# A change to a kernel

A Trainium2 kernel in raw Bass. Each change is traced through the code before it is run; then its result is given, and at the end why.

## The inputs

From the reference program:

~~~python
D_MODEL = 1024
BATCH = 1
SEQ = 256
DEPTH = 1
CHUNK = 64
N_HEADS_A = 4
HEAD_DIM_A = 64
WIDTH_A = N_HEADS_A * 2 * HEAD_DIM_A
Q_BLOCK = 128
N_HEADS_B = 8
HEAD_DIM_B = 64
WIDTH_B = N_HEADS_B * HEAD_DIM_B
N_PREV_CHUNKS = 8
REL_CLIP = 128
IN_COLS = 3 * WIDTH_A + 3 * WIDTH_B + 2 * D_MODEL
N_EXPERTS = 32
TOP_K = 4
D_FF = 1024
SWIGLU_ALPHA = 1.702
SWIGLU_LIMIT = 7.0
EXPERT_BLOCK = 128
DEEPNORM_ALPHA = (2 * DEPTH) ** 0.25
DEEPNORM_BETA = (8 * DEPTH) ** -0.25
LN_EPS = 1e-5
DEPTH_2 = 2
CONV_DIM = D_MODEL // 2
CONV_WIDTH = 3
HG_HEADS = 4
HG_DK = 128
HG_DV = (D_MODEL // 2) // HG_HEADS
HG_FDIM = HG_HEADS * HG_DK
HG_WIDTH = HG_HEADS * HG_DV
SB_HEADS = 16
SB_HEAD_DIM = D_MODEL // SB_HEADS
SB_WIDTH = SB_HEADS * SB_HEAD_DIM
D_FF_2 = 4 * D_MODEL
N_EVEN = (DEPTH_2 + 1) // 2
N_ODD = DEPTH_2 // 2
AB_IN = 3 * CONV_DIM + 2 * HG_FDIM + 2 * HG_WIDTH
AB_MIX = CONV_DIM + HG_WIDTH
EPS = 1e-6
_drawn_inputs = setup_inputs
def setup_inputs(seed=0):
    out = dict(first_inputs(seed))
    for name, value in second_inputs(seed + 1).items():
        if name != "x":
            out[name + "_2"] = value
    return out
def setup_inputs(seed=0):
    import zlib
    import numpy as np
    out = dict(_drawn_inputs(seed))
    spreads = {}
    factors = {'b_gate': 8.0,
     'lambda_q1': 24.707,
     'lambda_k1': 3.845,
     'lambda_q2': 4.682,
     'lambda_k2': 6.963,
     'subln_w': 5.234,
     'rel_bias': 8.0,
     'w_branch_b': 2.9,
     'b_router': 8.0,
     'b_exp_in': 8.0,
     'b_exp_out': 8.0,
     'norm_mix_2': 4.687,
     'norm_mlp_2': 23.16,
     'hg_norm_2': 64.0,
     'lb_logits_2': 7.597,
     'q_norm_2': 200.0,
     'k_norm_2': 200.0,
     'w_qkv_2': 8.0,
     'w_out_c_2': 8.0}
    for name, (base, spread) in spreads.items():
        noise = np.random.default_rng([zlib.crc32(name.encode()), seed]).standard_normal(out[name].shape)
        drawn = base * np.exp(spread * noise) if base else spread * noise
        out[name] = __import__('jax').numpy.asarray(drawn.astype(out[name].dtype))
    for name, factor in factors.items():
        out[name] = (out[name] * factor).astype(out[name].dtype)
    return out
~~~

## The kernel

This version passes the check below. Parts that the changes do not touch are left out, as marked.

~~~python
import math
from contextlib import ExitStack
import concourse.bass as bass
import concourse.mybir as mybir
F32 = mybir.dt.float32
F32R = mybir.dt.float32r
I32 = mybir.dt.int32
ALU = mybir.AluOpType
ACT = mybir.ActivationFunctionType
AX = mybir.AxisListType.X
ds = bass.ds
P = 128
D = 1024
S = 256
TT = S // P
KT = D // P
COLS = 512
# ... lines 18 to 22 left out
EPS_LN = 1e-5
EPS_RMS = 1e-6
SCALE = 64 ** -0.5
HA, DA = 4, 64
# ... lines 27 to 31 left out
E = 32
# ... lines 33 to 35 left out
class Core:
# ... lines 37 to 43 left out
    def sem(self, name):
        return self.ctx.enter_context(self.nc.semaphore(name))
class Stream:
    def __init__(self, c, name, slots):
        self.slots = slots
        self.arrived = [c.sem(f"{name}arrived{s}") for s in range(len(slots))]
        self.used = c.sem(name + "used")
# ... lines 51 to 56 left out
def make_experts(c):
# ... lines 58 to 71 left out
    halves = c.sb("moe_halves", [P, RING, BIG_CHUNK], ctx=c.moe)
# ... lines 73 to 82 left out
def make(nc, ctx, dram):
    c = Core(nc, ctx, dram)
    c.ident = c.sb("ident", [P, P])
# ... lines 86 to 92 left out
    c.mv = c.sb("mv", [P, TT, 2])
    c.rv = c.sb("rv", [P, TT])
    c.rs = c.sb("rs", [P, TT])
    c.spill = c.sb("spill", [1, PASSES * E + 1], I32)
    c.psum = ctx.enter_context(nc.psum_tensor("banks", [P, 8, COLS], F32))
    c.bank = [c.psum[:, b, :] for b in range(8)]
    c.arrived = [c.sem(f"arrived{s}") for s in range(RING)]
    c.high_ready = c.sem("high_ready")
    c.low_ready = c.sem("low_ready")
    c.used = c.sem("used")
    c.rv_ready = c.sem("rv_ready")
    c.rs_ready = c.sem("rs_ready")
    c.turned = c.sem("turned")
    c.xh_ready = c.sem("xh_ready")
    c.xl_ready = c.sem("xl_ready")
    c.vec_step = c.sem("vec_step")
# ... lines 109 to 118 left out
    c.mod_kept = c.sem("mod_kept")
    c.norm_loaded = c.sem("norm_loaded2")
    return c
def load_chunk(c, sp, n, slot, src, whole=False):
    if not isinstance(n, int) or n >= RING:
        sp.wait_ge(c.used if whole else c.low_ready, n - RING + 1)
    sp.dma_start(c.raw[:, slot], src).then_inc(c.arrived[slot], 16)
def split_high(c, act, n, lap, slot):
    act.wait_ge(c.arrived[slot], lap * 16)
    if not isinstance(n, int) or n >= RING:
        act.wait_ge(c.used, n - RING + 1)
    act.activation(c.wh[:, slot], c.raw[:, slot], ACT.Copy).then_inc(c.high_ready, 1)
# ... lines 131 to 134 left out
def multiply_last(c, pe, n, slot, k0, banks, xh=None, xl=None, long=False):
    xh, xl = xh or c.xth, xl or c.xtl
    pe.wait_ge(c.low_ready, n + 1)
    for m in range(len(banks)):
        toks = slice(m * P, m * P + P)
        for k in range(CK):
            for j, (x, w) in enumerate(((xh, c.wh), (xh, c.wl), (xl, c.wh))):
                mm = pe.matmul(banks[m][:, :], x[:, k0 + k, toks], w[:, slot, k], start=False,
                               stop=k == CK - 1 and j == 2, skip_group_check=long)
        if m < len(banks) - 1:
            mm.then_inc(c.tile_used, 1)
    mm.then_inc(c.used, 1)
def multiply_rows(c, pe, n, slot, k0, banks, first, last, xh=None, xl=None, long=False, turn=None):
    xh, xl = xh or c.xth, xl or c.xtl
    pe.wait_ge(c.low_ready, n + 1)
    for k in range(CK):
        if turn is not None and k % 2 == 0:
            pe.wait_ge(c.xl_ready, turn + (k0 + k) // 2 + 1)
        for m in range(len(banks)):
            toks = slice(m * P, m * P + P)
            for j, (x, w) in enumerate(((xh, c.wh), (xh, c.wl), (xl, c.wh))):
                mm = pe.matmul(banks[m][:, :], x[:, k0 + k, toks], w[:, slot, k],
                               start=first and k == 0 and j == 0, stop=last and k == CK - 1 and j == 2,
                               skip_group_check=long)
    mm.then_inc(c.used, 1)
def multiply_tile(c, pe, n, slot, k0, bank, m, first, done):
    pe.wait_ge(c.low_ready, n + 1)
    toks = slice(m * P, m * P + P)
    for k in range(CK):
        for j, (x, w) in enumerate(((c.xth, c.wh), (c.xth, c.wl), (c.xtl, c.wh))):
            mm = pe.matmul(bank[:, :], x[:, k0 + k, toks], w[:, slot, k], start=first and k == 0 and j == 0,
                           stop=k == CK - 1 and j == 2, skip_group_check=True)
    mm.then_inc(done, 1)
def multiply_cols(c, pe, n, slot, k0, banks, first, last, xh=None, xl=None, turn=None):
    xh, xl = xh or c.xth, xl or c.xtl
    pe.wait_ge(c.low_ready, n + 1)
    for k in range(CK):
        if turn is not None and k % 2 == 0:
            pe.wait_ge(c.xl_ready, turn + (k0 + k) // 2 + 1)
        for b in range(COLS // P):
            out = banks[b // 2][:, (b % 2) * S:(b % 2) * S + S]
            cols = slice(b * P, b * P + P)
            for j, (w, x) in enumerate(((c.wh, xh), (c.wh, xl), (c.wl, xh))):
                mm = pe.matmul(out, w[:, slot, k, cols], x[:, k0 + k, :],
                               start=first and k == 0 and j == 0 and b % 2 == 0,
                               stop=last and k == CK - 1 and j == 2, skip_group_check=True)
    mm.then_inc(c.used, 1)
def linked(c, dve, ins):
    c.chain += 1
    ins.then_inc(c.vec_step, 1)
    dve.wait_ge(c.vec_step, c.chain)
def root_act(c, act, v):
    act.wait_ge(c.rv_ready, v + 1)
    act.activation(c.rs[:, :], c.rv[:, :], ACT.Sqrt).then_inc(c.rs_ready, 1)
def layer_norm_dve(c, dve, v, x, gain, shift):
# ... lines 190 to 197 left out
    dve.reciprocal(c.rv[:, :], c.rv[:, :]).then_inc(c.rv_ready, 1)
    for m in range(TT):
        last = dve.scalar_tensor_tensor(x[:, m], x[:, m], c.mv[:, m, 0:1], gain, ALU.subtract, ALU.mult)
    linked(c, dve, last)
    dve.wait_ge(c.rs_ready, v + 1)
    for m in range(TT):
        last = dve.scalar_tensor_tensor(x[:, m], x[:, m], c.rs[:, m:m + 1], shift, ALU.mult, ALU.add)
# ... lines 205 to 219 left out
def turn_act(c, act, v, banks, kt=KT, at=0):
    for b in range(kt // 2):
        act.wait_ge(c.turned, v + b + 1)
        act.activation(c.xth[:, at + 2 * b:at + 2 * b + 2, :], banks[b][:, :].rearrange("p (k s) -> p k s", k=2),
                       ACT.Copy).then_inc(c.xh_ready, 1)
# ... lines 225 to 227 left out
        part = slice(at + 2 * b, at + 2 * b + 2)
# ... lines 229 to 236 left out
        self.layer, self.first, self.count, self.bank = layer, first, count, bank
        self.chunks = PANEL * count
        self.W = c.chunk
# ... lines 240 to 243 left out
        self.rows = rows
# ... lines 245 to 249 left out
def ada_source(c, layer, j):
    return rows_cols(c.dram["ada_w_2"][layer], j % 2 * 512, j // 2 * COLS)
GROUP = 32
def mod_chunk(c, pe, part, j):
# ... lines 254 to 256 left out
    pe.wait_ge(c.arrived[n % RING], (n // RING + 1) * 16)
    mod_product(c, pe, part, j, c.raw[:, n % RING]).then_inc(c.used, 1)
def mod_product(c, pe, part, j, rows):
    p, h = j // PANEL, j % PANEL
    for k in range(CK):
        mm = pe.matmul(c.bank[part.bank][k * GROUP:k * GROUP + GROUP, :],
                       c.silu[:, h * CK + k, PANELS - 1 - p:PANELS - 1 - p + GROUP],
                       rows[:, k], start=j == 0,
                       stop=j == part.chunks - 1, skip_group_check=True)
    return mm
# ... lines 267 to 273 left out
def mod_passed(c, eng, split_ready, part):
    eng.wait_ge(c.used, part.W + part.chunks - part.early)
    eng.sem_inc(split_ready, part.chunks - part.early)
# ... lines 277 to 280 left out
def mod_bias_dve(c, dve, part):
    dve.wait_ge(c.folded, part.number)
    dve.wait_ge(part.loaded, 16)
    dve.tensor_tensor(part.rows, c.bank[part.bank][0:part.count, :], part.rows, ALU.add).then_inc(part.done, 1)
# ... lines 285 to 297 left out
def mod_store_act(c, act, part):
    act.wait_ge(part.done, 1)
    row = part.layer * PANELS + part.first
    act.dma_start(c.mod_rows[row:row + part.count, :], part.rows).then_inc(c.mod_stored, 16)
# ... lines 302 to 306 left out
def phase_in(c):
    nc, d = c.nc, c.dram
    W = c.chunk
    panels = 10
    after = panels * 2
# ... lines 312 to 340 left out
    with ExitStack() as local, nc.Block() as block:
# ... lines 342 to 349 left out
        def _(sp):
# ... lines 351 to 359 left out
            for n in range(LOADED):
                if n == 1:
                    sp.wait_ge(norm_loaded, 32)
                if n == 2:
                    sp.wait_ge(c.rs_ready, 1)
# ... lines 365 to 380 left out
        def _(pool):
            pool.memset(c.ident[:, :], 0.0).then_inc(ident_step, 1)
# ... lines 383 to 418 left out
            pool.sem_inc(c.bias_ready, 1)
# ... lines 420 to 422 left out
            pool.sem_inc(c.bias_ready, 1)
# ... lines 424 to 449 left out
        def _(dve):
# ... lines 451 to 459 left out
            dve.reciprocal(c.rv[:, :], c.rv[:, :]).then_inc(c.rv_ready, 1)
            dve.wait_ge(norm_loaded, 32)
            for m in range(TT):
                linked(c, dve, dve.scalar_tensor_tensor(c.x[:, m], c.x[:, m], c.mv[:, m, 0:1], gain[:, :],
                                                        ALU.subtract, ALU.mult))
                if m == 0:
                    dve.wait_ge(c.rs_ready, 1)
# ... lines 467 to 508 left out
            dve.sem_inc(gates_ready, 1)
# ... lines 510 to 531 left out
def phase_attend(c):
# ... lines 533 to 549 left out
    with ExitStack() as local:
# ... lines 551 to 559 left out
        ss = c.sb("ss", [P, TT, HA], ctx=local)
        part = c.first_part = ModPart(c, 0, 0, FIRST_MOD, 7, c.va[0:FIRST_MOD, 0, :], a[:, 0].rearrange("p j s -> p (j s)"), "mod0a_")
        W, after = part.W, part.chunks
# ... lines 563 to 573 left out
        def _(pe):
            def scores(u):
# ... lines 576 to 579 left out
                for j in range(2):
                    half = slice(j * 64, j * 64 + 64)
                    out = c.bank[2 * (u % 2) + j][:, 0:S]
                    mm = pe.matmul(out, qk[half, 0, h, m * P:m * P + P], qk[half, 1, h, :],
                                   start=True, stop=True)
                mm.then_inc(scored, 1)
# ... lines 586 to 594 left out
            def mix(u):
# ... lines 596 to 599 left out
                for j in range(1 if u < diff else 2):
                    for k in range(TT):
                        wt = at[:, u % 2, (2 * j + k) * P:(2 * j + k) * P + P]
                        if u < diff:
                            mm = pe.matmul(c.bank[6][:, 0:P], wt, c.va[:, k, h * P:h * P + P],
                                           start=k == 0, stop=k == 1)
                        else:
                            v0 = (2 * h + j) * 64
                            mm = pe.matmul(c.bank[6][:, j * 64:j * 64 + 64], wt, c.vb[:, k, v0:v0 + 64],
                                           start=k == 0, stop=k == 1)
                mm.then_inc(mixed, 1)
# ... lines 611 to 632 left out
        def _(act):
# ... lines 634 to 636 left out
            def exps(u):
                act.wait_ge(maxed, u + 1)
                for j in range(2):
                    x = act.activation(e[:, u % 2, j], s[:, u % 2, j], ACT.Exp, bias=nmax[:, u % 2, j:j + 1],
                                       accum_out=total[:, u % 2, j:j + 1])
                x.then_inc(exped, 1)
            def key(u):
# ... lines 644 to 647 left out
                act.activation(at[:, u % 2, 0:w], c.bank[4 + u % 2][:, 0:w], ACT.Copy).then_inc(keyed, 1)
            for u in range(units + 1):
                if u < units:
                    exps(u)
                if u == units - 1:
                    act.sem_inc(c.high_ready, part.chunks)
                    split_high(c, act, W + after, (W + after) // RING + 1, after % RING)
                if u == units:
                    act.wait_ge(sub_rv, 1)
                    act.activation(ss[:, :, :], ss[:, :, :], ACT.Sqrt).then_inc(sub_rs, 1)
# ... lines 658 to 665 left out
        def _(dve):
            dve.wait_ge(c.bias_ready, 1)
            def bias(u):
# ... lines 669 to 700 left out
            def norm_a(step):
# ... lines 702 to 705 left out
                elif step == 2:
                    linked(c, dve, dve.tensor_scalar(ss[:, :, :], ss[:, :, :], 1.0 / 128, EPS_LN, ALU.mult, ALU.add))
                    dve.reciprocal(ss[:, :, :], ss[:, :, :]).then_inc(sub_rv, 1)
# ... lines 709 to 712 left out
            for u in range(units + 2):
# ... lines 714 to 717 left out
                if u == units + 1:
                    dve.sem_inc(c.low_ready, part.chunks)
# ... lines 720 to 742 left out
def phase_merge(c):
    nc, d = c.nc, c.dram
    W = c.chunk
    after = 8
    rest = PANELS - FIRST_MOD
    w_out = d["w_out"][0]
    st, it = c.moe_ring, c.items
# ... lines 750 to 766 left out
    with ExitStack() as local:
# ... lines 768 to 776 left out
        before = c.sb("before", [P, P], ctx=local)
# ... lines 778 to 788 left out
        part = ModPart(c, 0, FIRST_MOD, rest, 3, gb[0:rest, 0, :], gb[:, 1, :], "mod0b_")
        V = part.W + part.chunks
        @block.sync
        def _(sp):
            def expert(n):
                layer, e, which = first_chunks()[n]
                w = d["w_exp_in" if layer == 1 else "w_exp_out"][0, e]
                sp.dma_start(st.slots[n], (first_rows if layer == 1 else second_rows)(w, which)
                             ).then_inc(st.arrived[n], 16)
# ... lines 798 to 834 left out
        def _(act):
# ... lines 836 to 846 left out
            act.activation(wrh[:, :, :], wr[:, :, :], ACT.Copy).then_inc(router_split, 1)
# ... lines 848 to 860 left out
            act.activation(lt[:, :], c.bank[0][0:E, 0:S], ACT.Copy).then_inc(logits_kept, 1)
# ... lines 862 to 866 left out
        def _(dve):
# ... lines 868 to 882 left out
            for m in range(TT):
                linked(c, dve, gated(mg[:, m, 0:COLS], m, c.bank[m][:, :], slice(0, COLS)))
                dve.tensor_tensor(mg[:, m, 0:COLS], mg[:, m, 0:COLS], mg[:, m, COLS:D], ALU.add).then_inc(merged, 1)
            dve.wait_ge(merged, 2)
            for m in range(TT):
# ... lines 888 to 893 left out
                dve.tensor_tensor(mg[:, m, COLS:D], mg[:, m, COLS:D], gb[:, m, :], ALU.add).then_inc(merged, 1)
# ... lines 895 to 906 left out
            def stats(m):
                linked(c, dve, dve.bn_aggr(c.mv[:, m, :], c.stats[:, m].rearrange("p a b -> p (a b)")))
                linked(c, dve, dve.tensor_scalar(c.rv[:, m:m + 1], c.mv[:, m, 1:2], EPS_LN, None, ALU.add))
                dve.reciprocal(c.rv[:, m:m + 1], c.rv[:, m:m + 1]).then_inc(c.rv_ready, 1)
# ... lines 911 to 918 left out
            dve.wait_ge(c.rs_ready, 2)
# ... lines 920 to 926 left out
            dve.wait_ge(c.rs_ready, 3)
# ... lines 928 to 985 left out
        def _(pe):
# ... lines 987 to 1021 left out
            for k in range(KT):
                for j, (w, x) in enumerate(((wrh, c.xth), (wrl, c.xth), (wrh, c.xtl))):
                    mm = pe.matmul(c.bank[0][0:E, 0:S], w[:, k, :], x[:, k, :],
                                   start=k == 0 and j == 0, stop=k == KT - 1 and j == 2)
            mm.then_inc(logits_done, 1)
            pe.wait_ge(logits_kept, 1)
            for m in range(TT):
                mm = pe.transpose(c.bank[0][:, S + m * E:S + m * E + E], lt[:, m * P:m * P + P], c.ident[0:E, 0:E])
            mm.then_inc(logits_done, 1)
# ... lines 1031 to 1040 left out
ITEM = 6
FIRST = 4
SECONDS = 2
FRONT = 2
HALF = 64
FF = 1024
def first_rows(w, k):
    return w[ds(k * 2 * P, 2 * P), :].rearrange("(p r) n -> p (r n)", r=2)
def second_rows(w, j):
# ... lines 1050 to 1052 left out
        def sem(signal):
            return c.sem("item_" + signal)
# ... lines 1055 to 1063 left out
        self.turned = sem("turned")
# ... lines 1065 to 1083 left out
def gather_pe(c, pe, it, n, par, count):
    pe.wait_ge(it.chosen, n + 1)
    wide = count * CAP
    for g in range(2):
        bank = c.bank[hid_banks(c, par) + g]
        for k in range(CK):
            kk = g * CK + k
            rows = slice(kk // 2 * 2 * P + kk % 2, kk // 2 * 2 * P + kk % 2 + 2 * P - 1, 2)
            for m in range(TT):
                mm = pe.matmul(bank[:, k * wide:k * wide + wide], c.x[:, m, rows],
                               c.choice[:, m, 0:count, :].rearrange("p a s -> p (a s)"),
                               start=m == 0, stop=m == TT - 1)
        mm.then_inc(it.gathered, 1)
# ... lines 1097 to 1110 left out
def turn_back_pe(c, pe, it, seq, par):
    pe.wait_ge(it.weighed, seq + 1)
    for m in range(TT):
        t = pe.transpose(c.bank[hid_banks(c, par) + 1][:, m * P:m * P + P], c.weighed[:, m, :], c.ident[:, :])
# ... lines 1115 to 1119 left out
def first_layer_pe(c, st, pe, k, slot, laps, par, own):
    pe.wait_ge(st.arrived[slot], laps)
    for r in range(2):
        for pn in range(2):
            for half in range(2):
                at = r * 2 * FF + half * FF + pn * COLS
                mm = pe.matmul(c.bank[hid_banks(c, par) + pn][half * HALF:half * HALF + HALF, :],
# ... lines 1127 to 1135 stand in the diff
                           st.slots[slot][:, at:at + COLS], start=j == 0 and r == 0, stop=j == SECONDS - 1 and r == 3,
                           skip_group_check=True)
    mm.then_inc(st.used, 1)
def turn_hidden_pe(c, pe, it, seq, par):
    pe.wait_ge(it.gate_kept, seq + 1)
    pe.wait_ge(it.up_kept, seq + 1)
    for q in range(KT):
        pn, at = q // CK, q % CK
# ... lines 1144 to 1153 stand in the diff
                           start=False, stop=False, skip_group_check=True)
    mm.then_inc(it.combined, 1)
def keep_gate_act(c, st, act, it, seq, par, used):
    act.wait_ge(st.used, used)
# ... lines 1158 to 1163 left out
def sigmoid_act(c, act, it, seq):
    act.wait_ge(it.glu_ready, seq + 1)
    act.activation(c.sig[:, :, :], c.gate_half[:, :, :], ACT.Sigmoid, scale=1.702).then_inc(it.sig_ready, 1)
# ... lines 1167 to 1170 left out
def swiglu_dve(c, st, dve, it, seq, par, expert, free):
# ... lines 1172 to 1178 left out
    turned = c.psum[:, b0:b0 + 2, :].rearrange("p b (j x) -> p (b j) x", j=CK)
    def bias(at):
        return c.bias_in[:, ds(expert * 16 + at, 8)].unsqueeze(2).to_broadcast([P, 8, CAP])
    dve.wait_ge(it.turned, seq + 2)
    step(dve.tensor_tensor(c.gate_half[:, :, :], turned[:, :, 0:CAP], bias(0), ALU.add))
    dve.tensor_scalar(c.gate_half[:, :, :], c.gate_half[:, :, :], 7.0, None, ALU.min).then_inc(it.glu_ready, 1)
    step(dve.tensor_tensor(c.up_half[:, :, :], turned[:, :, CAP:SLOTS], bias(8), ALU.add))
# ... lines 1186 to 1190 left out
    dve.wait_ge(st.used, free)
# ... lines 1192 to 1194 left out
EXPERT_SLOTS = 10
BIG_CHUNK = 2 * CK * COLS
CYCLE = 10
# ... lines 1198 to 1204 left out
def first_chunks():
    turn = [(layer, 2 - layer, which) for layer, which in order_of(True)]
    return ([(1, 0, k) for k in range(FIRST)] + turn)[:EXPERT_SLOTS]
def phase_experts(c):
    nc, d = c.nc, c.dram
    W = c.chunk
    w1, w2 = d["w_exp_in"][0], d["w_exp_out"][0]
    st, it = c.moe_ring, c.items
# ... lines 1213 to 1223 left out
    c.ln2 = c.sb("ln2", [P, 2, D], ctx=c.exp)
    c.ln2_loaded = c.sem("ln2_loaded")
    def laps(lap, u, j):
        return lap * (16 * CYCLE * ITEM // EXPERT_SLOTS) + 16 * ((u * ITEM + FIRST + j) // EXPERT_SLOTS + 1)
    def slot(u, j):
        return (u * ITEM + FIRST + j) % EXPERT_SLOTS
    def used(seq, j):
        return seq * ITEM + (FIRST + j + 1)
    def turns(eng, body):
        with eng.Fori(0, E // CYCLE) as i:
            for u in range(CYCLE):
                body(i * CYCLE + u, i, u, True, True)
    ahead, last = E - 2, E - 1
    first_of_last = used(ahead, FIRST - 1)
    second_of_ahead = used(ahead, FIRST + SECONDS - 1)
    second_of_last = used(last, SECONDS - 1)
    def pair(lap, u):
# ... lines 1241 to 1246 stand in the diff
        bias_out = [t[0:E, :, :].rearrange("p a s -> p (a s)") for t in (c.gate_half, c.up_half)]
        weight_t = c.sb("weight_t", [E, S], ctx=local)
        @block.sync
        def _(sp):
            load_spill(sp, "sp")
            def turn(seq, lap, u, more, later):
                for j, (layer, which) in enumerate(order_of(more, later)):
                    if isinstance(seq, int) and used(seq, j) <= EXPERT_SLOTS:
                        continue
# ... lines 1256 to 1263 stand in the diff
                for u in range(CYCLE):
                    turn(i * CYCLE + u, i, u, True, True)
            for u in range(E % CYCLE):
# ... lines 1267 to 1269 left out
        def _(act):
# ... lines 1271 to 1274 left out
            for j, name in enumerate(("ln2_g", "ln2_b")):
                act.dma_start(c.ln2[:, j, :], d[name][0].partition_broadcast(P)).then_inc(c.ln2_loaded, 16)
            act.wait_ge(weight_turned, 1)
            act.copy(weight_t[:, :], c.bank[6][0:E, 0:S]).then_inc(weight_kept, 1)
            def turn(seq, lap, u, more, later):
                par = u % 2
                keep_gate_act(c, st, act, it, seq, par, seq * ITEM + FIRST)
                if par and more:
                    keep_low_act(c, act, it, pair(lap, u + 1), 1 - par, 2)
                sigmoid_act(c, act, it, seq)
                keep_back_act(c, act, it, seq, par)
                keep_y_act(c, st, act, it, seq, par, used(seq, FRONT + SECONDS - 1))
            turns(act, turn)
            keep_gate_act(c, st, act, it, ahead, 0, ahead * ITEM + FIRST)
# ... lines 1289 to 1296 left out
        def _(dve):
# ... lines 1298 to 1301 left out
            def turn(seq, lap, u, more, later):
# ... lines 1303 to 1310 left out
                if not par and later:
                    dve.wait_ge(it.gathered, pair(lap, u) * 2 + 2)
# ... lines 1313 to 1321 left out
        def _(pe):
            for started in (it.turned, it.combined):
                pe.sem_inc(started, 1)
# ... lines 1325 to 1342 left out
            def turn(seq, lap, u, more, later):
                par = u % 2
                if par and more:
                    gather_pe(c, pe, it, pair(lap, u + 1), 1 - par, 2)
                turn_hidden_pe(c, pe, it, seq, par)
                if par and more:
                    rows_ready(pe, it, pair(lap, u + 1))
                for j, (layer, which) in enumerate(order_of(more)):
                    if layer == 1:
                        if which == FIRST - 1:
                            combine_pe(c, pe, it, seq, par)
                        first_layer_pe(c, st, pe, which, slot(u, j), laps(lap, u, j), 1 - par, 1 - par)
                    else:
                        if which == 0:
                            pe.wait_ge(it.hidden, seq + 1)
                            turn_back_pe(c, pe, it, seq, par)
                        second_layer_pe(c, st, pe, which, slot(u, j), laps(lap, u, j), par)
            turns(pe, turn)
            lap = E // CYCLE
            turn_hidden_pe(c, pe, it, ahead, 0)
            for k in range(FIRST):
# ... lines 1364 to 1366 left out
                first_layer_pe(c, st, pe, k, slot(0, k), laps(lap, 0, k), 1, 1)
            for j in range(SECONDS):
                second_layer_pe(c, st, pe, j, slot(0, FIRST + j), laps(lap, 0, FIRST + j), 0)
                if j == 0:
                    turn_hidden_pe(c, pe, it, last, 1)
            pe.wait_ge(it.hidden, last + 1)
            turn_back_pe(c, pe, it, last, 1)
# ... lines 1374 to 1381 stand in the diff
    w1, w2 = d["w_exp_in"][0], d["w_exp_out"][0]
    st = Stream(c, "spill_", c.moe_ring.slots[0:SPILL_SLOTS])
    it = c.items
    def items(eng, name, body):
        count = eng.alloc_register("spill_seq_" + name)
        eng.reg_mov(count, E)
        with eng.If(c.any_spill[name]):
            with eng.Fori(1, PASSES) as b:
                with eng.Fori(0, E) as e:
                    flag = eng.value_load(c.spill[0:1, ds(b * E + e, 1)], min_val=0, max_val=1)
                    with eng.If(flag):
                        seq = eng.snap(count, min_val=E, max_val=E + S * TOPK // CAP - 1)
                        body(seq, b * E + e, e)
# ... lines 1395 to 1405 stand in the diff
    def gathers(seq):
        return seq + (E // 2 - E)
    def used(seq, n):
        return seq * ITEM + (SPILL_SLOTS + n - E * ITEM)
    def spill_sp(sp):
        def body(seq, item, e):
            for j in range(ITEM):
                w = (w1 if j < FIRST else w2)[ds(e, 1)].rearrange("a r c -> (a r) c")
                sp.wait_ge(st.used, used(seq, j + 1 - SPILL_SLOTS))
                sp.dma_start(st.slots[j % SPILL_SLOTS], first_rows(w, j) if j < FIRST else second_rows(w, j - FIRST)
                             ).then_inc(st.arrived[j % SPILL_SLOTS], 16)
        items(sp, "sp", body)
    def spill_act(act):
        def body(seq, item, e):
# ... lines 1420 to 1423 left out
            keep_y_act(c, st, act, it, seq, 0, used(seq, ITEM))
# ... lines 1425 to 1435 left out
    def spill_pe(pe):
        pe.sem_inc(st.used, SPILL_SLOTS)
# ... lines 1438 to 1454 left out
def high(c, act, n):
    split_high(c, act, n, n // RING + 1, n % RING)
def gain_dve(c, dve, layer, j):
    dve.wait_ge(c.norm_loaded, 64)
    dve.wait_ge(c.mod_kept, layer + 1 if j == 0 else 2 * layer + 1)
    linked(c, dve, dve.scalar_tensor_tensor(c.gain_cols[:, :], mod_cols(c, layer, 3 * j + 1), 1.0,
                                            c.norm_cols[:, layer, j, :], ALU.add, ALU.mult))
def mod_cols(c, layer, vector):
    return c.mod_cols[:, layer, vector * KT:vector * KT + KT]
def modulate_act(c, act, v, banks, layer, j, parts=range(KT // 2)):
    shift = mod_cols(c, layer, 3 * j)
    for b in parts:
        act.wait_ge(c.turned, v + b + 1)
        for k in (2 * b, 2 * b + 1):
            h = act.activation(c.ht[:, k, :], banks[b][:, k % 2 * S:k % 2 * S + S], ACT.Identity,
                               bias=shift[:, k:k + 1], scale=c.gain_cols[:, k:k + 1])
# ... lines 1471 to 1473 left out
        part = slice(2 * b, 2 * b + 2)
# ... lines 1475 to 1481 left out
def make_second(c):
# ... lines 1483 to 1485 left out
    c.gain_cols = c.sb("gain_cols", [P, KT], ctx=c.two)
    c.ss = c.sb("ss2", [P, TT], ctx=c.two)
    c.half_ss = c.sb("half_ss", [P, 2, TT], ctx=c.two)
    c.first_ss = c.sb("first_ss", [P, TT], ctx=c.two)
    c.x_ready = c.sem("x_ready")
# ... lines 1491 to 1494 left out
def norm_stats_dve(c, dve, v, m, halves):
    for h in range(2):
        st = dve.bn_stats(c.stats[:, m, h, :], halves[h])
    linked(c, dve, st)
    linked(c, dve, dve.bn_aggr(c.mv[:, m, :], c.stats[:, m].rearrange("p a b -> p (a b)")))
    linked(c, dve, dve.tensor_scalar(c.rv[:, m:m + 1], c.mv[:, m, 1:2], EPS_LN, None, ALU.add))
    dve.reciprocal(c.rv[:, m:m + 1], c.rv[:, m:m + 1]).then_inc(c.rv_ready, 1)
def norm_apply_dve(c, dve, v, m, source, gain, shift):
    linked(c, dve, dve.scalar_tensor_tensor(c.x[:, m].rearrange("p (h n) -> p h n", h=2), source, c.mv[:, m, 0:1],
                                            gain.rearrange("p (h n) -> p h n", h=2), ALU.subtract, ALU.mult))
    dve.wait_ge(c.rs_ready, v + 1)
    dve.scalar_tensor_tensor(c.x[:, m], c.x[:, m], c.rs[:, m:m + 1], shift, ALU.mult, ALU.add).then_inc(c.x_ready, 1)
def root_tile_act(c, act, v, m):
    act.wait_ge(c.rv_ready, v + 1)
    act.activation(c.rs[:, m:m + 1], c.rv[:, m:m + 1], ACT.Sqrt).then_inc(c.rs_ready, 1)
def square_tile_act(c, act, m, junk, ready):
    act.wait_ge(c.x_ready, ready)
    act.activation(junk[:, m], c.x[:, m], ACT.Square, accum_out=c.ss[:, m:m + 1]).then_inc(c.squared, 1)
def rms_tile_dve(c, dve, m, squared):
    dve.wait_ge(c.squared, squared)
    linked(c, dve, dve.tensor_scalar(c.ss[:, m:m + 1], c.ss[:, m:m + 1], 1.0 / D, EPS_RMS, ALU.mult, ALU.add))
    dve.reciprocal(c.rv[:, m:m + 1], c.ss[:, m:m + 1]).then_inc(c.rv_ready, 1)
def diag_tile_dve(c, dve, v, m):
    dve.wait_ge(c.rs_ready, v + 1)
    dve.tensor_scalar(c.diag[:, m, :], c.ident[:, :], c.rs[:, m:m + 1], None, ALU.mult).then_inc(c.h_ready, 1)
# ... lines 1520 to 1529 left out
BEFORE = 4
# ... lines 1531 to 1583 left out
def halves(t, w):
# ... lines 1585 to 1626 left out
def scale_dve(c, dve, l):
# ... lines 1628 to 1631 left out
    dve.tensor_tensor(halves(c.qq[l % 2][:, :, :], w)[:, :, 1], halves(c.q[:, :, :], w)[:, :, 1],
                      halves(c.dd[l % 2], w)[:, :, 1], ALU.mult)
    dve.tensor_tensor(halves(c.kk[l % 2][:, :, :], w)[:, :, 0], halves(c.key[:, :, :], w)[:, :, 0],
                      halves(c.dd[l % 2], w)[:, :, 0], ALU.mult).then_inc(c.scaled, 1)
def phase_project_ab(c):
    nc, d = c.nc, c.dram
    W = c.chunk
    ring = c.moe_ring
# ... lines 1640 to 1642 left out
        return c.bank[at:at + 2]
    spill_sp, spill_act, spill_dve, spill_pe = spill_bodies(c)
    c.moe_summed = c.sem("moe_summed")
    lns = 3
# ... lines 1647 to 1652 stand in the diff
    sigmoid_ready = c.sem("hg_sigmoid")
# ... lines 1654 to 1660 stand in the diff
    c.ya = c.sb("ya", [P, 4, S], ctx=cm)
    c.q = c.sb("q", [P, HG, S], ctx=cm)
    c.f = c.sb("f", [P, HG, S], ctx=cm)
    c.v = c.sb("v", [P, TT, D2], ctx=cm)
# ... lines 1665 to 1672 left out
    part = c.scan_part = ModPart(c, 1, 0, SCAN_MOD, 7, mod_rows[:, :], c.kk[1][:, 0:2].rearrange("p h s -> p (h s)"),
                                 "mod1a_")
    part.early = BEFORE
    part.W = c.chunk + 2 * panels
    junk = c.ht[:, :, :].rearrange("p (m k) s -> p m (k s)", m=TT)
    def free(place):
        return E * ITEM - (E * ITEM - 1 - place) % EXPERT_SLOTS
    block = c.block
# ... lines 1681 to 1691 stand in the diff
            gate_load(c, sp, 0)
            load_static(c, sp, RING, 2 * panels + RING)
        @block.gpsimd
        def _(pool):
            pool.wait_ge(c.moe_summed, 2)
# ... lines 1697 to 1717 left out
                pool.memset(t[:, :, :], 0.0).then_inc(c.zeroed, 1)
            pool.wait_ge(conv_done, 1)
            for t in c.qq:
                pool.memset(t[:, :, :], 0.0).then_inc(c.zeroed, 1)
# ... lines 1722 to 1734 stand in the diff
            with nc.allow_non_contiguous_dma(reason="3072 numbers, once"):
                act.dma_start(c.conv[:, :, :], d["conv_w_2"][0].rearrange("w (k p) -> p w k", p=P)
                              ).then_inc(conv_loaded, 16)
                act.dma_start(c.lb_in[:, :, :], d["lb_logits_2"].rearrange("r (k p) -> p r k", p=P)
                              ).then_inc(conv_loaded, 16)
            for n in range(AHEAD, 10):
                high(c, act, W + n)
            act.wait_ge(c.lb_step, 1)
            act.activation(c.lb[:, :, :], c.lb[:, :, :], ACT.Exp).then_inc(c.lb_exp, 1)
            for n in range(10, 2 * panels):
                high(c, act, W + n)
# ... lines 1746 to 1749 left out
            for h in range(HG):
                act.activation(c.key[:, h], c.f[:, h], ACT.Identity, bias=c.lb2[:, 1, h:h + 1],
                               scale=c.lb2[:, 2, h:h + 1])
            for h in range(HG):
                x = act.activation(c.f[:, h], c.f[:, h], ACT.Ln, bias=c.lb2[:, 0, h:h + 1], scale=c.lb2[:, 1, h:h + 1])
            x.then_inc(c.forget, 1)
            act.wait_ge(c.used, W + 12)
            act.activation(c.hg[:, :, :], c.psum[:, 0:2, :], ACT.Sigmoid).then_inc(sigmoid_ready, 1)
            for l in (1, 2):
                decay_act(c, act, l)
# ... lines 1760 to 1776 stand in the diff
            halve_dve(c, dve, 16, (2, 3))
            for p in range(panels):
                for n in range(2 * p + 2, min(2 * p + 4, 2 * panels)):
# ... lines 1780 to 1799 left out
                for b in range(2):
# ... lines 1801 to 1805 left out
                    elif p == 2:
                        last = dve.tensor_tensor(c.ac[:, tiles, :], wide, c.ac[:, tiles, :], ALU.mult)
                    elif kinds[p] == "T":
                        last = dve.tensor_copy(outs[p][:, tiles, :], wide)
                    elif p == 6:
# ... lines 1811 to 1814 left out
                if p == 2:
# ... lines 1816 to 1822 left out
                            last = dve.scalar_tensor_tensor(c.ya[:, k, back:S], c.ac[:, k, 0:S - back],
                                                            c.conv[:, 2 - back, k:k + 1], c.ya[:, k, back:S],
                                                            ALU.mult, ALU.add)
                        linked(c, dve, last)
# ... lines 1827 to 1836 stand in the diff
                    pe.wait_ge(evacuated, p - 1)
                for h in range(2):
                    n = W + 2 * p + h
                    if p == 0:
# ... lines 1841 to 1844 left out
def phase_recur(c):
    nc, d = c.nc, c.dram
    W = c.chunk + PANEL * SCAN_MOD - BEFORE
# ... lines 1848 to 1857 left out
    with ExitStack() as local:
# ... lines 1859 to 1861 left out
        part = c.scan_part
# ... lines 1863 to 1865 left out
        def _(sp):
            load_static(c, sp, RING, part.chunks - BEFORE + 4 + LOADED)
# ... lines 1868 to 1874 left out
        def _(act):
# ... lines 1876 to 1880 left out
            act.activation(c.xth[:, 0:4, :], c.ya[:, :, :], ACT.Copy).then_inc(ya_split, 1)
# ... lines 1882 to 1884 left out
            act.activation(kk0[:, :, :].rearrange("p h s -> p (h s)").rearrange("p (m n) -> p m n", m=TT),
                           c.psum[:, 4:6, :], ACT.Square).then_inc(out_step, 1)
# ... lines 1887 to 1896 left out
        def _(dve):
# ... lines 1898 to 1930 left out
            dve.reciprocal(sq[:, :, :], sq[:, :, :]).then_inc(out_step, 1)
# ... lines 1932 to 1951 left out
        def _(pe):
            def pairs(l):
# ... lines 1954 to 1958 left out
                for m in range(TT if l < levels - 1 else 1):
                    for h in range(HG):
                        m2 = m if l < levels - 1 else 1
                        mm = pe.matmul(c.bank[2 * (l % 2) + m][:, h * P:h * P + P], k[:, h, m * P:m * P + P],
                                       q[:, h, m2 * P:m2 * P + P], start=True, stop=True)
                mm.then_inc(c.paired, 1)
            def sums(l):
                pe.wait_ge(masked, l + 1)
                for m in range(TT if l < levels - 1 else 1):
                    for h in range(HG):
                        m2 = m if l < levels - 1 else 1
                        mm = pe.matmul(c.bank[4 + m2][:, h * P:h * P + P],
# ... lines 1971 to 1973 left out
                mm.then_inc(summed, 1)
# ... lines 1975 to 1992 left out
def add_first_dve(c, dve, used, banks, gate):
# ... lines 1994 to 1996 left out
        last = dve.tensor_tensor(c.x[:, m, 0:COLS], c.x[:, m, 0:COLS], c.h[:, m, 0:COLS], ALU.add)
    last.then_inc(c.x_ready, 1)
def gate_tile_dve(c, dve, m, banks, gate):
    linked(c, dve, dve.tensor_tensor(c.h[:, m, COLS:D], banks[m], gate[:, COLS:D], ALU.mult))
def add_tile_dve(c, dve, m):
    dve.tensor_tensor(c.x[:, m, COLS:D], c.x[:, m, COLS:D], c.h[:, m, COLS:D], ALU.add).then_inc(c.x_ready, 1)
# ... lines 2003 to 2006 left out
def factor_dve(c, dve, site, m):
# ... lines 2008 to 2010 left out
    dve.reciprocal(c.rv[:, m:m + 1], c.rv[:, m:m + 1]).then_inc(c.rv_ready, 1)
# ... lines 2012 to 2025 left out
def squares_act(c, act, site, junk):
    v, seen = FIRST_RMS + TT + TT * site, SEEN + SEEN_EACH * site
    act.wait_ge(c.x_ready, seen + 1)
# ... lines 2029 to 2031 left out
    for m in range(TT):
        act.wait_ge(c.x_ready, seen + 2 + m)
# ... lines 2034 to 2043 left out
def phase_mlp(c, layer):
    nc, d = c.nc, c.dram
    W = c.chunk
# ... lines 2047 to 2051 left out
    with ExitStack() as local:
# ... lines 2053 to 2073 left out
        def _(act):
            modulate_act(c, act, turn, c.bank[4:8], layer, 1)
            act.sem_inc(c.relu_ready, 2) if layer == 0 else None
            def quarter(i, more):
# ... lines 2078 to 2081 left out
                for p in range(2):
# ... lines 2083 to 2088 left out
                    act.activation(ah[:, CK * p:CK * p + CK, :], relu[:, p], ACT.Square).then_inc(c.act_high, 1)
# ... lines 2090 to 2097 left out
        def _(dve):
            halve_dve(c, dve, turn)
            dve.sem_inc(c.act_ready, 2) if layer == 0 else None
# ... lines 2101 to 2160 left out
SB = 16
SD = D // SB
def phase_qkv(c):
    nc, d = c.nc, c.dram
    W = c.chunk
# ... lines 2166 to 2181 left out
    with ExitStack() as local:
# ... lines 2183 to 2185 left out
        ss = c.sb("head_ss", [P, TT * SB], ctx=local)
# ... lines 2187 to 2192 left out
        def _(pool):
            pool.wait_ge(c.x_ready, SEEN + 2 * SEEN_EACH)
# ... lines 2195 to 2202 left out
        def _(act):
# ... lines 2204 to 2206 left out
            for p in range(panels):
                for n in range(2 * p + 2, min(2 * p + 4, 2 * panels)):
                    high(c, act, W + n)
                if p in (1, 3):
# ... lines 2211 to 2215 left out
                    act.activation(ss[:, :], ss[:, :], ACT.Sqrt).then_inc(head_rs, 1)
                if p in (3, 5):
                    t = p // 2 - 1
                    for b in range(4):
                        act.wait_ge(qk_turned, 4 * t + b + 1)
                        act.activation((c.qt, c.kt)[t][:, 2 * b:2 * b + 2, :],
                                       c.bank[4 + b].rearrange("p (k s) -> p k s", k=2), ACT.Copy).then_inc(qk_kept, 1)
        @block.vector
        def _(dve):
            halve_dve(c, dve, 26)
            for p in range(panels):
# ... lines 2227 to 2234 left out
                dve.tensor_copy(out[:, :, cols], c.psum[:, p % 2 * 2:p % 2 * 2 + 2, :]).then_inc(evacuated, 1)
                if p in (1, 3):
# ... lines 2237 to 2241 left out
                    dve.reciprocal(ss[:, :], ss[:, :]).then_inc(head_rv, 1)
# ... lines 2243 to 2270 left out
def phase_stick(c):
    nc, d = c.nc, c.dram
    W = c.chunk + PANEL * STICK_MOD
# ... lines 2274 to 2285 left out
    with ExitStack() as local:
# ... lines 2287 to 2292 left out
        part = ModPart(c, 1, SCAN_MOD, STICK_MOD, 7, mod_rows[:, :], rest[:, 0].rearrange("p j s -> p (j s)"), "mod1b_")
# ... lines 2294 to 2304 left out
        def _(pe):
            def scores(u):
# ... lines 2307 to 2309 left out
                for j in range(2):
                    half = slice(j * 64, j * 64 + 64)
                    mm = pe.matmul(c.bank[2 * m + j][:, 0:w], c.qt[half, u // 2, m * P:m * P + P],
                                   c.kt[half, u // 2, 0:w], start=True, stop=True)
                mm.then_inc(scored, 1)
# ... lines 2315 to 2323 left out
            def mix(u):
# ... lines 2325 to 2327 left out
                for j in range(2):
                    for k in range(u % 2 + 1):
                        v0 = (u // 2 * 2 + j) * SD
                        mm = pe.matmul(c.bank[6][:, j * SD:j * SD + SD],
                                       at[:, u % 2, (2 * j + k) * P:(2 * j + k) * P + P], c.v16[:, k, v0:v0 + SD],
                                       start=k == 0, stop=k == u % 2)
                mm.then_inc(mixed, 1)
# ... lines 2335 to 2363 left out
        def _(act):
            mod_bias_load(c, act, part)
            def split(u):
# ... lines 2367 to 2373 left out
                act.activation(rest[:, u % 2, :, 0:width(u)], z, ACT.Sigmoid, scale=-1.0).then_inc(broken, 1)
# ... lines 2375 to 2445 left out
def phase_store(c, out):
    stored = c.sem("stored")
    @c.block.sync
    def _(sp):
        seen = SEEN + 3 * SEEN_EACH
        sp.wait_ge(c.x_ready, seen + 1)
        for m in range(TT):
            sp.dma_start(out[0, m * P:m * P + P, 0:COLS], c.x[:, m, 0:COLS]).then_inc(stored, 16)
        for m in range(TT):
            sp.wait_ge(c.x_ready, seen + 2 + m)
            sp.dma_start(out[0, m * P:m * P + P, COLS:D], c.x[:, m, COLS:D]).then_inc(stored, 16)
# ... lines 2457 to 2502 left out
~~~

## The check

Each version is built for the chip and then run in the instruction-level simulator with its race detector on. The run must end, and the outputs must be finite and agree with the reference within bounds. A version can fail by a data race, a semaphore race, a deadlock, NaN or inf, wrong values, a read of memory that it has not written, or a refusal by the build. The simulator fills memory that was never written with NaN and refuses most reads of bytes that still belong to an earlier tile. The race detector takes semaphore waits and drains, with what follows from them, as order. Queue order serves between TensorE's matmuls and transposes, except in the row-tile case below; on another engine it does not order a compute instruction's write after an earlier compute instruction's read, whatever the distance. It also counts as data races, when nothing orders them, two engines on one PSUM bank and 32-partition quadrant, reads included; two matmuls from different row tiles of one tiling mode into one bank and quadrant; and two Pool instructions in which different Q7 cores both read or both write the same 16 partitions, the cores being counted from each operand's start partition. A wait on an engine's compute instruction covers its earlier compute instructions. Most reads of SBUF or PSUM bytes last written under another tensor's name are refused, padding included.

## Change 1, to the kernel above

~~~diff
--- before.py
+++ after.py
@@ -1127,9 +1127,11 @@
                                c.xs[:, 2 * k + r, own * CAP:own * CAP + CAP], st.slots[slot][:, at:at + COLS], start=k == 0 and r == 0,
                                stop=k == FIRST - 1 and r == 1, skip_group_check=True)
     mm.then_inc(st.used, 1)
-def second_layer_pe(c, st, pe, j, slot, laps, par):
+def second_layer_pe(c, st, pe, j, slot, laps, par, halves=None):
     pe.wait_ge(st.arrived[slot], laps)
     for r in range(4):
+        if halves is not None and r == 2:
+            pe.wait_ge(halves, 16 * (E * ITEM // EXPERT_SLOTS + 1))
         for half in range(2):
             at = r * D + half * COLS
             mm = pe.matmul(c.bank[hid_banks(c, par)][half * HALF:half * HALF + HALF, :], c.acts[:, 4 * j + r, :],
@@ -1144,10 +1146,12 @@
         t = pe.transpose(c.bank[hid_banks(c, par) + pn][:, q % CK * P:q % CK * P + P],
                          c.hid[:, pn, at::CK], c.ident[:, :])
     t.then_inc(it.turned, 1)
-def combine_pe(c, pe, it, seq, par):
+def combine_pe(c, pe, it, seq, par, tile_done=None):
     pe.wait_ge(it.y_kept, seq + 1)
     pe.wait_ge(it.back_kept, seq + 1)
     for m in range(TT):
+        if m and tile_done is not None:
+            mm.then_inc(tile_done, 1)
         for half in range(2):
             rows = slice(half * HALF, half * HALF + HALF)
             mm = pe.matmul(c.bank[2 * m + half], c.back[rows, m * P:m * P + P], c.y[rows, :],
@@ -1241,6 +1245,8 @@
         return lap * (CYCLE // 2) + u // 2
     block = c.block
     c.any_spill = {}
+    c.tile_summed = c.sem("tile_summed")
+    c.last_half = st.arrived[(E * ITEM) % EXPERT_SLOTS]
     def load_spill(eng, name):
         c.any_spill[name] = eng.value_load(c.spill[0:1, PASSES * E:PASSES * E + 1], min_val=0, max_val=1)
     with ExitStack() as local:
@@ -1256,8 +1262,15 @@
                     sp.wait_ge(st.used, used(seq, j) - EXPERT_SLOTS)
                     e = seq + 1 if layer == 1 else seq
                     w = (w1 if layer == 1 else w2)[ds(e, 1)].rearrange("a r c -> (a r) c")
-                    sp.dma_start(st.slots[slot(u, j)], (first_rows if layer == 1 else second_rows)(w, which)
-                                 ).then_inc(st.arrived[slot(u, j)], 16)
+                    rows = (first_rows if layer == 1 else second_rows)(w, which)
+                    if isinstance(seq, int) and seq == last and j == SECONDS - 1:
+                        sp.dma_start(st.slots[slot(u, j)][:, 0:2 * D], rows[:, 0:2 * D]
+                                     ).then_inc(st.arrived[slot(u, j)], 16)
+                        sp.wait_ge(st.used, E * ITEM - EXPERT_SLOTS + 1)
+                        sp.dma_start(st.slots[slot(u, j)][:, 2 * D:4 * D], rows[:, 2 * D:4 * D]
+                                     ).then_inc(c.last_half, 16)
+                    else:
+                        sp.dma_start(st.slots[slot(u, j)], rows).then_inc(st.arrived[slot(u, j)], 16)
             for u in range(CYCLE):
                 turn(u, 0, u, True, True)
             with sp.Fori(1, E // CYCLE) as i:
@@ -1374,8 +1387,8 @@
             for j in range(SECONDS):
                 if j == SECONDS - 1:
                     combine_pe(c, pe, it, ahead, 0)
-                second_layer_pe(c, st, pe, j, slot(1, j), laps(lap, 1, j), 1)
-            combine_pe(c, pe, it, last, 1)
+                second_layer_pe(c, st, pe, j, slot(1, j), laps(lap, 1, j), 1, c.last_half if j == SECONDS - 1 else None)
+            combine_pe(c, pe, it, last, 1, c.tile_summed)
 SPILL_SLOTS = 3
 def spill_bodies(c):
     d = c.dram
@@ -1395,11 +1408,13 @@
                         eng.reg_add(count, count, 1)
                     eng.nop()
             if name == "pe":
-                eng.transpose(c.bank[7][:, 0:P], c.ident[:, :], c.ident[:, :]).then_inc(c.moe_summed, 1)
+                eng.transpose(c.bank[5][:, 0:P], c.ident[:, :], c.ident[:, :]).then_inc(c.moe_summed, 1)
             else:
                 eng.wait_ge(c.moe_summed, 1)
             eng.nop()
-        if name != "pe":
+        if name == "dve":
+            eng.wait_ge(c.tile_summed, 1)
+        elif name != "pe":
             eng.wait_ge(it.combined, E + 1)
     def laps(seq, j):
         return seq * (16 * ITEM // SPILL_SLOTS) + 16 * (j // SPILL_SLOTS + 1 - E * ITEM // SPILL_SLOTS)
@@ -1647,6 +1662,7 @@
     panels = 7
     kinds = "TTTTTNN"
     evacuated = c.sem("ab_evacuated")
+    stat_step = c.sem("stat_step")
     conv_loaded = c.sem("conv_loaded")
     mask_step = c.mask_step = c.sem("mask_step")
     c.masks = 1 + 3 * 7
@@ -1654,7 +1670,7 @@
     cm = c.hgrn
     with ExitStack() as early:
         gap = c.sb("gap", [P, BEFORE, CK, COLS], ctx=early)
-    gap_loaded = [c.sem(f"gap_loaded{j}") for j in range(BEFORE // 2)]
+    gap_loaded = ring.arrived[EXPERT_SLOTS - 5:EXPERT_SLOTS - 5 + BEFORE // 2]
     c.h = c.sb("h", [P, TT, D], ctx=cm)
     c.ab = c.sb("ab", [P, 4, S], ctx=cm)
     c.ac = c.sb("ac", [P, 4, S], ctx=cm)
@@ -1681,11 +1697,14 @@
     if True:
         @block.sync
         def _(sp):
+            for n in range(BEFORE):
+                if n % 2 == 0:
+                    sp.wait_ge(ring.used, free(EXPERT_SLOTS - 5 + n // 2))
+                sp.dma_start(gap[:, n], ada_source(c, 1, n)).then_inc(gap_loaded[n // 2], 16)
             for n in range(RING):
                 if n % 2 == 0:
                     sp.wait_ge(ring.used, free(EXPERT_SLOTS - 1 - RING // 2 + n // 2))
                 load_chunk(c, sp, W + n, (W + n) % RING, static_source(c, W + n))
-                sp.dma_start(gap[:, n], ada_source(c, 1, n)).then_inc(gap_loaded[n // 2], 16)
             spill_sp(sp)
             sp.wait_ge(c.moe_summed, 2)
             sp.wait_ge(c.mod_stored, 32)
@@ -1722,13 +1741,20 @@
         @block.scalar
         def _(act):
             spill_act(act)
-            high(c, act, W)
+            act.activation(junk[:, 1], c.psum[:, 2:4, :].rearrange("p h n -> p (h n)"), ACT.Identity, accum_out=c.ss[:, 1:2]
+                           ).then_inc(stat_step, 1)
+            act.wait_ge(stat_step, 1)
+            act.activation(c.mv[:, 1, 0:1], c.ss[:, 1:2], ACT.Copy, scale=-1.0 / D).then_inc(stat_step, 1)
             root_tile_act(c, act, lns, 0)
+            act.wait_ge(stat_step, 2)
+            act.activation(junk[:, 1], c.psum[:, 2:4, :].rearrange("p h n -> p (h n)"), ACT.Square, bias=c.mv[:, 1, 0:1],
+                           accum_out=c.mv[:, 1, 1:2]).then_inc(stat_step, 1)
             square_tile_act(c, act, 0, junk, 1)
             root_tile_act(c, act, lns + 1, 1)
             root_tile_act(c, act, FIRST_RMS, 0)
             square_tile_act(c, act, 1, junk, 2)
             root_tile_act(c, act, FIRST_RMS + 1, 1)
+            high(c, act, W)
             modulate_act(c, act, 16, turn_banks, 0, 0, (0, 1))
             high(c, act, W + 1)
             modulate_act(c, act, 16, turn_banks, 0, 0, (2, 3))
@@ -1760,17 +1786,24 @@
         @block.vector
         def _(dve):
             spill_dve(dve)
-            dve.sem_inc(c.moe_summed, 2)
-            gain_dve(c, dve, 0, 0)
+            norm_stats_dve(c, dve, lns, 0, c.bank[0:2])
             dve.wait_ge(c.ln2_loaded, 32)
-            norm_stats_dve(c, dve, lns, 0, c.bank[0:2])
             norm_apply_dve(c, dve, lns, 0, c.psum[:, 0:2, :], c.ln2[:, 0, :], c.ln2[:, 1, :])
-            norm_stats_dve(c, dve, lns + 1, 1, c.bank[2:4])
+            dve.wait_ge(stat_step, 3)
+            linked(c, dve, dve.tensor_scalar(c.rv[:, 1:2], c.mv[:, 1, 1:2], 1.0 / D, EPS_LN, ALU.mult, ALU.add))
+            dve.reciprocal(c.rv[:, 1:2], c.rv[:, 1:2]).then_inc(c.rv_ready, 1)
+            linked(c, dve, dve.scalar_tensor_tensor(c.x[:, 1].rearrange("p (h n) -> p h n", h=2), c.psum[:, 2:4, :],
+                                                    c.mv[:, 1, 0:1], c.ln2[:, 0, :].rearrange("p (h n) -> p h n", h=2),
+                                                    ALU.add, ALU.mult))
             rms_tile_dve(c, dve, 0, 1)
-            norm_apply_dve(c, dve, lns + 1, 1, c.psum[:, 2:4, :], c.ln2[:, 0, :], c.ln2[:, 1, :])
+            dve.wait_ge(c.rs_ready, lns + 2)
+            dve.scalar_tensor_tensor(c.x[:, 1], c.x[:, 1], c.rs[:, 1:2], c.ln2[:, 1, :], ALU.mult, ALU.add
+                                     ).then_inc(c.x_ready, 1)
             diag_tile_dve(c, dve, FIRST_RMS, 0)
             rms_tile_dve(c, dve, 1, 2)
             diag_tile_dve(c, dve, FIRST_RMS + 1, 1)
+            dve.sem_inc(c.moe_summed, 2)
+            gain_dve(c, dve, 0, 0)
             low(c, dve, W)
             halve_dve(c, dve, 16, (0, 1))
             low(c, dve, W + 1)
@@ -1827,10 +1860,10 @@
                     dve.tensor_tensor(c.ya[:, :, :], c.ya[:, :, :], c.ab[:, :, :], ALU.mult).then_inc(conv_done, 1)
         @block.tensor
         def _(pe):
+            for j in range(BEFORE):
+                pe.wait_ge(gap_loaded[j // 2], 16 * (E * ITEM // EXPERT_SLOTS + 2))
+                mod_product(c, pe, part, j, gap[:, j])
             spill_pe(pe)
-            for j in range(BEFORE):
-                pe.wait_ge(gap_loaded[j // 2], 32)
-                mod_product(c, pe, part, j, gap[:, j])
             scale_turn_tiles_pe(c, pe, 0, turn_banks)
             for p in range(panels):
                 if p >= 2:
~~~

### Trace

1. Hunks in diff order.
- `second_layer_pe`: optional wait on `halves` before r == 2.
- `combine_pe`: optional increment on the last matmul of tile m = 0.
- `phase_experts`: semaphore `tile_summed`; alias `last_half` = `st.arrived[(E * ITEM) % EXPERT_SLOTS]`.
- SP: the last expert chunk is loaded as two DMAs.
- PE tail: passes the two new arguments.
- `items`: the transpose moves from bank 7 to bank 5; DVE waits `tile_summed` in place of `combined`.
- `phase_project_ab`: `stat_step`; `gap_loaded` becomes `ring.arrived[5:7]`; the gap loads move to the front of SP.
- ACT: tile 1's mean and variance from banks 2, 3 into `junk`, `ss`, `mv`; `high(c, act, W)` later.
- DVE: reordered norm, with the `moe_summed` increment later.
- PE: the gap products precede `spill_pe`.

2. Is the split load counted right? E * ITEM = 192 and 192 % 10 = 2, so `last_half` is arrived[2]. For seq 31, u = 1, j = 1, `slot` gives (6 + 4 + 1) % 10 = 1. Slot 1 holds places 1, 11, ..., 191, 20 fills, 320. `laps(3, 1, 1)` = 288 + 32 = 320, met by the first half alone. Slot 2 has places 2 ... 182, 19 fills, 304; the second half makes 320, and the wait is 16 * (19 + 1) = 320. Matmuls r = 0, 1 read columns 0 to 2D - 1, and r = 2, 3 read 2D to 4D - 1, the same split as the DMAs.

3. Can arrived[2] be met by the wrong increment? The extra DMA follows `sp.wait_ge(st.used, E * ITEM - EXPERT_SLOTS + 1)`, 183, which place 182's matmuls raise after their wait at 304. The slot's old reader is place 181, covered by the ordinary wait at 192 - 10 = 182. Place 182 does not need the last chunk, so SP cannot block it. Closed.

4. Gap semaphores: slot 5 holds 5 ... 185 and slot 6 holds 6 ... 186, 19 fills each, 304. Two gap DMAs each add 32, giving 336 = 16 * (19 + 2), the full count, which the Trainium skill demands before DMA data is trusted. `free(5)` = 192 - 186 % 10 = 186 and `free(6)` = 187, exactly the consumption of places 185 and 186, whose waits at 304 are then past. No semaphore race.

5. Do the gap bytes lie in slots 5 and 6? `gap` is 4 * 8 KiB = 32 KiB, two 16 KiB slots. Formerly its loads followed `free(7)` = 188 and `free(8)` = 189; now 186 and 187. The slot addresses are in left-out lines. The pairing `n // 2` with slots 5 and 6 matches two chunks per slot, and raw keeps slots 7 and 8. Nothing printed contradicts it; this stays a residual doubt.

6. PE order: the gap products write bank 7 with `start=j == 0` before `spill_pe`. Bank 7's last readers belong to item 31, if `hid_banks` puts parity 1 at 6, 7 (left out). The last `combine_pe` waits `y_kept` and `back_kept`, and `turn_back_pe` follows a wait on `hidden`, so those reads are over. Does the spill clobber bank 7? `keep_y_act(c, st, act, it, seq, 0, ...)` shows parity 0, and the transpose moves off bank 7 to bank 5; the spill's PE body is left out. Bank 5's own readers end before `combine_pe` through `back_kept`. The bits belong per bank, so bank 4 and 5 starts leave bank 7's partial sums alone.

7. `tile_summed`: at m = 1 the `mm` still names m = 0, half = 1, bank 1. The Trainium skill says matmuls complete in program order, so banks 0 and 1 are final. DVE then reads only `c.bank[0:2]` while PE writes banks 2 and 3: different banks. With a spill, DVE has also waited `moe_summed` at 1 inside the If, after every spilled combine. The write of `c.x[:, 0]` follows PE's gathers, which precede the combine on the queue.

8. ACT and DVE on banks 2, 3: ACT still waits `combined` at E + 1 = 33. It reads them in the Identity (stat_step 1) and the Square (stat_step 3). DVE reads `c.psum[:, 2:4, :]` only after `dve.wait_ge(stat_step, 3)`. No collision. The next PE writes into `turn_banks` come through `scale_turn_tiles_pe`, body left out; both `diag_tile_dve` calls come after the linked read of banks 2, 3, as before.

9. ACT hazards. `junk[:, 1]` written by Identity and then by Square: the wait at 1 is between. Written again by `square_tile_act` m = 1: `x_ready` 2 follows DVE's wait on stat_step 3. `ss[:, 1:2]` is read by the Copy and later overwritten: the wait at 2 is between. The bias `mv[:, 1, 0:1]` is read after the wait at 2, so it is not stale. DVE's `bn_aggr` writes `mv[:, 0]`, other bytes. The three increments are serialised by waits at 1 and 2, so `stat_step` does not race.

10. Values: the Copy stores -sum / D; the Square accumulates (x - mean)^2; DVE takes 1/D and adds EPS_LN, then the reciprocal, and ACT the root. The subtraction became `ALU.add` of the negative mean. Correct. Shapes: two contiguous banks give 1024, and `junk[:, 1]` has KT / 2 * S = 4 * 256 = 1024. PSUM reads into SBUF are legal for ACT, with [P, 1] bias and accumulator.

11. Is there a cycle? With lns = 3, DVE raises rv_ready to 4 from tile 0; ACT's root gives rs 4; DVE applies, x_ready 1; ACT's Square gives stat_step 3, then squared 1. DVE raises rv 5, waits squared 1, raises rv 6, waits rs 5. ACT's second root needs only rv 5. Then x_ready 2, and ACT's root on rv 6 gives the rs that the first diag needs; squared 2 leads to rv 7 and the last root. No link needs `moe_summed`.

12. Reuse of rv and rs: `rms_tile_dve` m = 0 overwrites `rv[:, 0:1]` after rs 4, so ACT has read it. ACT overwrites `rs[:, 0:1]` after x_ready 1, and `rs[:, 1:2]` after x_ready 2, each raised by the reader. Closed.

13. The late `dve.sem_inc(c.moe_summed, 2)`: SP and Pool wait at 2. PE's spill increment alone is 1, so it cannot release them. DVE increments before `gain_dve`, whose `norm_loaded` wait may need SP, so no cycle. It no longer waits `combined` itself, but stat_step 3 carries ACT's wait at 33. SP issues gap and raw loads before that wait, so PE's products and `high(c, act, W)` are fed.

14. Semaphore total: two added (`tile_summed`, `stat_step`) and two gap semaphores dropped. No new SBUF tiles.

15. Weighing: no certain fault appears. The riskiest new access is the earlier gap DMA into recycled slot bytes, closed by `free(EXPERT_SLOTS - 5 + n // 2)` if the gap is those slots; second is bank 7 held across the spill. For banks 2, 3 the closing line is `dve.wait_ge(stat_step, 3)`. The forecast is a pass.

Verdict before the run: it passes the check (chance of passing: 79 in 100).

### Result

The version failed with a data race.

~~~text
RaceCondition: Single-core race (core 0)
READ(gain_cols) without proper synchronization with prior op WRITE(gain_cols) which is DVE instruction #642, but this READ is only synchronized with DVE instructions through #641.
Prior Instruction I-5871 : DVE TensorScalarPtr wait:S[mod_kept]>=1 out=[dt.float32@gain_cols_set:[[8, 128], [1, 8]]] in=[dt.float32@mod_cols_set+8:[[96, 128], [1, 8]], 1, dt.float32@norm_cols_set:[[32, 128], [1, 8]]] op0=AluOpType.add reverse0=False op1=AluOpType.mult reverse1=False apply_transpose=False is_tensor_scalar_addr=False is_scalar_tensor_tensor=True is_tensor_tensor_scan=False negate_second_output=False  update:S[vec_step]++1
Current Instruction I-5633 : ACT Activation wait:S[turned]>=17 out=[dt.float32@ht_set:[[2048, 128], [1, 256]]] in=[dt.float32@banks_set+2048:[[4096, 128], [1, 256]], dt.float32@mod_cols_set:[[96, 128], [1, 1]], dt.float32@gain_cols_set:[[8, 128], [1, 1]], 0] func=ActivationFunctionType.Identity 
~~~

## Trying a fix

ACT's read of `gain_cols` in `modulate_act`, behind `turned` >= 17, is covered only through DVE #641; `mod_kept` >= 1 and the write `vec_step`++1 belong to DVE #642, the `scalar_tensor_tensor` of `gain_dve(c, dve, 0, 0)`. `modulate_act` has no wait on that write. It used to precede both diagonals, so `h_ready`, the transposes and `turned` likely carried it to ACT; PE's body is left out. Change 1 put `gain_dve` after the last `diag_tile_dve`, which must be #641, so the path ends one instruction short. The repair puts the gain before that diagonal. The `moe_summed` increment must go ahead of it, because the gain's loads may depend on it. After `rms_tile_dve(c, dve, 1, 2)` both still follow the `stat_step` wait at 3. Other printed calls show no such reordering.

~~~diff
--- before.py
+++ after.py
@@ -1802,7 +1802,7 @@
             diag_tile_dve(c, dve, FIRST_RMS, 0)
             rms_tile_dve(c, dve, 1, 2)
-            diag_tile_dve(c, dve, FIRST_RMS + 1, 1)
             dve.sem_inc(c.moe_summed, 2)
             gain_dve(c, dve, 0, 0)
+            diag_tile_dve(c, dve, FIRST_RMS + 1, 1)
             low(c, dve, W)
             halve_dve(c, dve, 16, (0, 1))
~~~

The gain write and its `vec_step` wait now precede the last diagonal, whose `h_ready` increment already reaches ACT's read. SP and Pool are still released before the gain's waits, and only after `stat_step` 3, hence after the last combine. Before the change the gain stood ahead of both diagonals, so no new cycle is expected. The remaining risk is a second fault in the recycled gap slots or the spill path, whose lines are partly left out. Chance of passing: 82 in 100.

The patched version passed the check.

The run confirms that the gain, placed ahead of the last diagonal, is ordered before ACT's scaled read; the patched version was not run on a chip. It cures the fault. It gives up part of the delay of the gain: the gain still follows the norms and the first diagonal, but the last diagonal now also waits for `mod_kept` and `norm_loaded`. The try's "must go ahead of it", of `moe_summed`, is too strong: it guesses at left-out lines.

## Why change 1 failed

The deciding rule is the check's: a wait on an engine's compute instruction covers its earlier compute instructions, never a later one. The `linked` wait inside `gain_dve` holds DVE and not ACT. Before the change, the same chain from the diagonals to `turned` covered the write, because the gain stood ahead of the norm and both diagonals. PE's part of that chain stands in left-out lines; the message's limit of #641 and the pass with the gain moved fit it.

A chip is exposed too: the Trainium skill says engines run in parallel and synchronise only through semaphores. `gain_dve` may still be writing `gain_cols` while ACT scales with unset gains (not run).

The trace in hindsight. Step 13 went wrong. It treated "The late `dve.sem_inc(c.moe_summed, 2)`" and `gain_dve` as a question of cycles, of who is released and of the wait on `combined`, and never asked who reads what `gain_dve` writes. Step 15's "no certain fault appears" and its forecast of a pass are false for the same reason. Step 1 had already reduced the move to "the `moe_summed` increment later", leaving `gain_dve` out.

The printed code showed the reader: ACT calls `modulate_act` right after `high(c, act, W)`. Step 8 even followed the diagonals towards `scale_turn_tiles_pe`, but checked that path only for banks 2 and 3.

`shift`, taken from `mod_cols`, may have lost its order in the same way, because the printed `mod_kept` wait sits in `gain_dve`; the writer of `mod_cols` is left out. The patched version puts that wait ahead of the last diagonal as well.

The counts recomputed for the split load, the gap semaphores and the root chain in steps 2, 4 and 11 hold. The patched version passed, so no second fault was met on the paths that this run executed.

To carry over. When a compute producer is moved later on its queue, list every reader of what it writes on other engines, and check that a chain of waits still leads to each reader from the producer, or from a compute instruction or a drain after its new place on that queue, not merely that no cycle arises.
